# A change to a kernel

A Trainium2 kernel in raw Bass. Each change is traced through the code before it is run; then its result is given, and at the end why.

## The inputs

From the reference program:

~~~python
D_MODEL = 1024
BATCH = 1
SEQ = 512
DEPTH = 2
HEAD_DIM = 64
ROPE_DIMS = HEAD_DIM // 4
ROPE_THETA = 500000.0
Q_BLOCK = 128
CONV_W = 3
CONV_WIDTH = 512
DIFF_HEADS = 4
DIFF_V_DIM = 2 * HEAD_DIM
NSA_HEADS = 8
NSA_GROUPS = 2
NSA_HPG = NSA_HEADS // NSA_GROUPS
CMP_BLOCK = 32
CMP_STRIDE = 16
SEL_BLOCK = 64
SEL_TOPK = 16
N_LOCAL_SEL = 2
WINDOW = 512
PHI_HIDDEN = 128
BRANCH_WIDTH = 512
N_BRANCHES = 3
D_FF = 2816
ALPHA = (2 * DEPTH) ** 0.25
BETA = (8 * DEPTH) ** -0.25
LN_EPS = 1e-5
NEG = -1e30
BIG = 1e30
COL_SIZES = (CONV_WIDTH, CONV_WIDTH, CONV_WIDTH,
             DIFF_HEADS * 2 * HEAD_DIM, DIFF_HEADS * 2 * HEAD_DIM, DIFF_HEADS * DIFF_V_DIM,
             NSA_HEADS * HEAD_DIM, 6 * NSA_GROUPS * HEAD_DIM, N_BRANCHES * NSA_HEADS,
             N_BRANCHES * D_MODEL)
D_IN = sum(COL_SIZES)
SPLIT_POINTS = tuple(int(c) for c in np.cumsum(COL_SIZES)[:-1])
N_MIXERS = 2
N_A_LAYERS = (DEPTH + 1) // 2
N_B_LAYERS = DEPTH // 2
RMS_EPS = 1e-6
def setup_inputs(seed=0):
    out = dict(first_inputs(seed))
    for name, value in second_inputs(seed + 1).items():
        if name != "x":
            out[name + "_2"] = value
    return out
def setup_inputs(seed=0):
    import zlib
    import numpy as np
    out = dict(_drawn_inputs(seed))
    spreads = {}
    factors = {'diff_lambda': 2.957,
     'diff_subln': 6.569,
     'ffn_conv_b': 3.234,
     'a_gate_b_2': 8.0,
     'b_w1_2': 8.0,
     'b_w2_2': 8.0,
     'b_a0_2': 3.055,
     'b_a1_2': 3.023,
     'b_a2_2': 3.154,
     'b_gn_b_2': 8.0,
     'nsa_cmp_pos': 4.416,
     'a_conv_b_2': 3.256,
     'a_b_out_2': 3.48}
    for name, (base, spread) in spreads.items():
        noise = np.random.default_rng([zlib.crc32(name.encode()), seed]).standard_normal(out[name].shape)
        drawn = base * np.exp(spread * noise) if base else spread * noise
        out[name] = __import__('jax').numpy.asarray(drawn.astype(out[name].dtype))
    for name, factor in factors.items():
        out[name] = (out[name] * factor).astype(out[name].dtype)
    return out
~~~

## The kernel

This version passes the check below. Parts that the changes do not touch are left out, as marked.

~~~python
import concourse.bass as bass
from concourse import mybir
from concourse.alu_op_type import AluOpType as ALU
from contextlib import ExitStack
import math
import numpy as np
F32 = mybir.dt.float32
F32R = mybir.dt.float32r
ACT = mybir.ActivationFunctionType
AXX = mybir.AxisListType.X
P = 128
S = 512
D = 1024
KT = D // P
ST = S // P
DEPTH = 2
HD = 64
# ... lines 18 to 22 left out
NCMP = (S - CMP_BLOCK) // CMP_STRIDE + 1
DFF = 2816
FT = DFF // P
# ... lines 26 to 28 left out
SCALE = HD ** -0.5
RING = 4
# ... lines 31 to 42 left out
Z_AB, Z_AC, Z_AV, Z_DQ, Z_DK, Z_NQ, Z_KC, Z_VC, Z_KS, Z_KW = 0, 4, 8, 12, 16, 20, 24, 25, 26, 27
# ... lines 44 to 48 left out
ROPE_HALF = 8
VSG_N = 2 * P + 3 * NH
PCOL = {}
# ... lines 52 to 66 left out
MH, MT = 4, 2
# ... lines 68 to 73 left out
RC = S // P
QU = 4
CH = 64
NC = S // CH
RU = NC * KT // QU
U_WO = 8
SUB = 32
C_LRU_IN, C_LRU_GATE, C_LRU_OUT = 16, 4, 8
C_RKV, C_LORA, C_RWO = 24, 4, 8
# ... lines 83 to 94 left out
B_RWKV = B_K1 + C_MK
B_LORA = B_RWKV + RING
B_V = B_RWKV + KT + C_LORA
B_R = B_V + KT
# ... lines 99 to 103 left out
def n_split(c):
    if c < CPL:
        return c if c <= B_PHI else c - C_PHI
    return DEPTH * SPL + sum(min(max(c - b, 0), n) for b, n in SPLIT_RUNS)
HI0 = KT
SRC = {n: KT * i for i, n in enumerate(("lru_in", "lru_out", "q0", "o0", "up0", "rec", "rwo", "q1", "o1", "up1"))}
# ... lines 110 to 152 left out
def build(nc, a, out, stop=None):
    ctx = ExitStack()
    with ctx:
# ... lines 156 to 159 left out
        ps = ctx.enter_context(nc.psum_tensor("ps", [P, 8, 512], F32))
# ... lines 161 to 171 left out
        X, XL = over("X", 0, KT), over("X_lo", 0, KT, F32R)
        AH = over("source_hi", 8, KT, F32R)
        XH, XHF = AH, AH.bitcast(F32)
        Z = over("Z", 16, 28)
# ... lines 176 to 182 left out
        def tiles(*parts):
            return [t[:, i, :] for t in parts for i in range(t.shape[1])]
        SWAP = over("SWAP", 68, 2)
# ... lines 186 to 198 left out
        T = over("T", 8, KT)
        N, NL = over("N", 56, KT), over("N_lo", 56, KT, F32R)
# ... lines 201 to 207 left out
        VSG = sb("VSG", [P, ST, VSG_N])
# ... lines 209 to 213 left out
        PAR = sb("PAR", [P, NPAR])
# ... lines 215 to 219 left out
        AM = sb("AM", [P, 2, 4, 4])
# ... lines 221 to 223 left out
        def cst(name):
            c, n = CCOL[name]
            return CST[:, c:c + n]
# ... lines 227 to 230 left out
        used = sem("used")
        x_in = [sem(f"x_in{h}") for h in range(4)]
# ... lines 233 to 279 left out
        JUNK = sb("JUNK", [P, 1])
        MIXED = sb("MIXED", [P, KT, S])
# ... lines 282 to 293 left out
        VSGF = VSG[:].rearrange("p t n -> p (t n)")
# ... lines 295 to 297 left out
        MIX_G, MIX_V, MIX_R = Z[:, 16:24, :], MIXED, N
        BONUS = MIXED
        REC_HI, REC_LO = XL, NL
        KSQ, GROWTH = Z[:, 24:28, :], Z[:, 26:28, :]
        TW, TA_, TG = Y[0:HD, 8, :], Y[HD:P, 8, :], Y[:, 10, :]
        AR = over("AR", 8, 2 * KT).rearrange("p (a n) s -> p a n s", a=2)
        TURNING = [t.rearrange("p n s -> p (n s)").rearrange("p (l i c x) -> p l i c x", l=2, i=2, c=NC)
# ... lines 305 to 308 left out
        BH, KH, VH = [by_pair(t, 1) for t in TURNING[:3]]
        OUT_LOW = by_pair(TURNING[3], 0)
        def by_chunk(x):
            return x.rearrange("p (c t) -> p c t", c=NC)
# ... lines 313 to 319 left out
        SOLVE = Z[:, 24:28, :].rearrange("p k s -> p (k s)").rearrange("p (i s t) -> p i s t", i=2, s=SUB)
        DIAG = [t.rearrange("p (e n t) -> p e n t", e=2, n=KT)[:, e]
# ... lines 322 to 331 left out
        for L in range(2):
# ... lines 333 to 336 left out
            LANES.append(dict(
                g1=g1.rearrange("p (q a t) -> p q a t", q=QU, a=2), g2=g2.rearrange("p (q a t) -> p q a t", q=QU, a=2),
                bktok=bktok.rearrange("p (a i e c) -> p a i e c", a=2, i=QU // 2, e=2),
# ... lines 340 to 346 stand in the diff
        TOK_BK, TOK_V, KEY = twin(0, 0, 2 * P), ps[:, 0, 2 * P:4 * P], twin(0, 0, 2 * P)
# ... lines 348 to 355 left out
        def par2(name, i=0, n=None):
            c, m = P2COL[name]
            return PAR2[:, c + i:c + (m if n is None else i + n)]
        def cst2(name, i=0, n=None):
            c, m = C2COL[name]
            return CST2[:, c + i:c + (m if n is None else i + n)]
# ... lines 362 to 384 left out
        MEM_FACTOR, MEM_FACTOR_T = SOLVE_TMP[:, 0:S2], MS[:, 0, 0:2]
# ... lines 386 to 398 left out
        src_hi, src_lo = sem("src_hi"), sem("src_lo")
# ... lines 400 to 402 left out
        mix = sem("mix")
        rkv = sem("rkv")
# ... lines 405 to 407 left out
        kk = {k: sem(f"kk_{k}") for k in ("sum", "root", "cast", "done")}
        cum = sem("cum")
        rw = {k: sem(f"rw_{k}") for k in (
            "lora_a", "g2", "exp", "hat", "gram", "ext", "cut", "out0", "out1", "in", "solved", "back", "diag", "r", "prod", "bonus", "bv", "bias",
            "tr", "tok", "g1", "g1m", "x0", "xd", "xtd", "g2g", "g2m", "z", "zc", "xt1", "xt1c", "sh", "p", "pt", "ut", "utc",
            "kp",
            "y", "yc", "center", "sq", "var", "root", "yn", "yt", "out", "hi", "s")}
        D1 = nc.dram_tensor("diag_in", (2, RC, 2, QU // 2, 2, P, SUB), F32).ap()
        D2 = nc.dram_tensor("diag_out", (2, RC, KT // 2, 2, P, SUB), F32).ap()
# ... lines 417 to 422 stand in the diff
            for j in range(RING):
                sp.dma_start(ring[:, j, :], a["weights"][j]).then_inc(landed[j], 16)
                if j == 0:
                    for h in range(KT // 2):
                        two = slice(2 * h, 2 * h + 2)
                        sp.dma_start(X[:, two, :], a["x"][:, two, :]).then_inc(x_in[h], 16)
            sp.dma_start(CST[:], a["cst"]).then_inc(cst_in, 16)
            sp.dma_start(PAR2[:], a["par2"]).then_inc(par2_in, 16)
            def quads(first, end):
                with sp.Fori(first, end) as q:
                    for j in range(RING):
                        sp.wait_ge(used, q * RING + (j + 1 - RING))
# ... lines 435 to 446 stand in the diff
            for j in range(RING):
                sp.wait_ge(used, B_RWO - RING + j + 1)
# ... lines 449 to 455 stand in the diff
            for h in range(2):
                for i, n in enumerate((0, 4)):
                    sp.wait_ge(xr2, 6 * KT + 2 * h + i + 1)
                    sp.dma_start(out[:, n:n + 2, TOKENS[h]], X[:, n:n + 2, TOKENS[h]]).then_inc(out_done, 16)
            sp.wait_ge(out_done, 2 * KT // 2 * 16)
        @block.tensor
        def _(pe):
# ... lines 463 to 474 left out
            def w(j, k):
                return ring[:, j, k * P:k * P + P]
# ... lines 477 to 540 left out
            def product(split, j, bank, hi, lo, between={}):
                for k in range(KT):
                    weights_at(split, j, k)
                    if k in between:
                        between[k]()
                    ins = three(ps[:, bank, :], wh(j, k), wl(j, k), tile(hi, k), tile(lo, k), k == 0, k == KT - 1)
                ins.then_inc(used, 1)
# ... lines 548 to 623 left out
            def values(l, u):
                kind, qi, which = UNITS[u]
                if u == 0:
                    pe.wait_ge(cs_step, l * CS_STEPS + 2)
                elif U_CS <= u < U_SEL:
                    pe.wait_ge(cs_out, l * ST + u - U_CS + 1)
                else:
                    pe.wait_ge(at_out, l * NU + u)
                if kind == "diff":
                    for i in range(2):
                        copied(copy_at(l, u, i))
                        h, t = 2 * which + i, HEADS_BEFORE[u] + i
                        for kb in range(qi + 1):
                            ins = mm(ps[:, 6, i * P:i * P + P], PT[:, t % 4, kb * P:kb * P + P], DV[:, kb, h * P:h * P + P],
                                     start=(kb == 0), stop=(kb == qi))
                else:
                    copied(copy_at(l, u, 2))
                    copied(copy_at(l, u, 3))
                    for kb in range(qi + 1):
                        for g in range(NG):
                            c = kind * P + g * HD
                            ins = mm(ps[g * HD:g * HD + HD, 6, 0:2 * P], VSG[:, kb, c:c + HD], PT[:, 2 * g:2 * g + 2, kb * P:kb * P + P],
                                     start=(kb == 0), stop=(kb == qi))
                ins.then_inc(at_av, 1)
# ... lines 648 to 685 left out
                    ins = nc.tensor.transpose(ps[:, 6, kv * NB:kv * NB + NB], HB[:, kv, :], cst("ident")[0:NB, 0:NB])
# ... lines 687 to 710 left out
                        ins = nc.tensor.transpose(ps[0:NCMP, 4 + h // 4, (h % 4) * P:(h % 4) * P + P], CS[:, qi, h, :], cst("ident"))
# ... lines 712 to 741 left out
                            ins = nc.tensor.transpose(ps[:, 4 + c, t * P:t * P + P], YB[:, t, c, :], cst("ident"))
# ... lines 743 to 870 left out
            def tail(l):
# ... lines 872 to 875 left out
                def values(c):
                    half, j = c // RING, c % RING
                    pe.wait_ge(w_lo, n_split(B + c + half * C_MQ) + 1)
                    for t in range(2):
                        for e in range(2):
                            k, r = 2 * j + e, slice(e * 512, e * 512 + 512)
                            ins = three(ps[:, 6 - 2 * half + t, :], MNH[:, k, t * P:t * P + P], MNL[:, k, t * P:t * P + P],
                                        RH[:, j, r], RL[:, j, r], k == 0, k == KT - 1)
                    ins.then_inc(used, 1)
# ... lines 885 to 978 left out
            for c in range(C_LRU_GATE):
                half = c // 2
# ... lines 981 to 1016 left out
            def key_tile(n, first=0, end=KT):
                c = key_chunk(n)
                if first == 0:
                    arrived(c // RING, c % RING)
                for k in range(first, end):
                    ins = mm(ps[:, KEY_BANK[n], :], w(c % RING, k), MIX_K[:, k, :], start=(k == 0), stop=(k == KT - 1))
                if end == KT:
                    ins.then_inc(used, 1)
                return ins
# ... lines 1026 to 1038 stand in the diff
                pe.wait_ge(mix, k + 1)
                if k == 0:
                    pe.wait_ge(rkv, n + 1)
# ... lines 1042 to 1059 left out
            for k in range(KT):
                pe.wait_ge(mix, 2 * KT + k + 1)
# ... lines 1062 to 1066 left out
            for k in range(KT):
                pe.wait_ge(mix, 3 * KT + k + 1)
                ins = mm(ps[:, 6, :], w(1, k), MIX_G[:, k, :], start=(k == 0), stop=(k == KT - 1))
            ins.then_inc(used, 1)
# ... lines 1071 to 1077 stand in the diff
                    if n >= 3:
                        pe.wait_ge(lw, n - 2)
                        pe.wait_ge(la, 3 + n - 2)
                    mm(ps[:, 1 + n % 3, :], ring[0:HD, 2, n * P:n * P + P], TW, start=True, stop=True).then_inc(lora, 1)
                    ins = mm(ps[:, 4 + n % 3, :], ring[HD:P, 2, n * P:n * P + P], TA_, start=True, stop=True)
                    ins.then_inc(rw["lora_a"] if n < KT - 1 else used, 1)
# ... lines 1084 to 1093 stand in the diff
            key_tile(4, 0, 3)
            arrived(QL, 2)
            pe.wait_ge(la, 3)
            lora_tiles(0, 3)
            key_tile(4, 3, 5)
            lora_tiles(3, 5)
            key_tile(4, 5, 6)
            lora_tiles(5, KT)
            pe.wait_ge(rw["g2"], 1)
# ... lines 1103 to 1120 stand in the diff
            def diagonal_grams(n):
                pe.wait_ge(rw["hat"], n + 1)
                if n >= 1:
                    pe.wait_ge(rw["ext"], n)
                for c in range(NC):
                    own, t = slice(c % 2 * HD, c % 2 * HD + HD), slice(c * CH, c * CH + CH)
                    for h in range(2):
# ... lines 1128 to 1158 stand in the diff
            pe.wait_ge(src_lo, SRC["rec"] + KT)
            def bonus(n):
# ... lines 1161 to 1163 left out
                mm(ps[:, 4 + n % 2, :], cst2("ones"), TMP[n % 2], start=True, stop=True).then_inc(rw["bonus"], 1)
            for n in range(KT):
                c = B_R + n
                if n < RING:
# ... lines 1168 to 1174 stand in the diff
                c, L = u // 2, u % 2
                return LANES[L], QU * L, slice(c * CH, c * CH + CH), c
            def heads(first=0, end=QU // 2):
                for i in range(first, end):
                    for e, half in ((0, 0), (1, 1), (1, 0), (0, 1)):
                        own, far = [slice(x * HD, x * HD + HD) for x in (half, 1 - half)]
                        yield i, e, 1 - half, slice(e * HD, e * HD + HD), own, far
            def turn_tokens(u):
                B, n0, t, c = unit(u)
                for i in range(QU // 2):
                    x = slice(i * P, i * P + P)
                    for src, dst in zip(TURNING, (TOK_BK[:, 0, x], TOK_BK[:, 1, x], TOK_V[:, x])):
                        ins = nc.tensor.transpose(dst, src[:, u % 2, i, c, :], cst("ident"))
# ... lines 1188 to 1249 left out
            def outputs(u):
# ... lines 1251 to 1256 left out
                if c < NC - 1:
                    for pair in (0, 1):
                        for i, e, b, rows, own, far in heads(pair, pair + 1):
                            mm(NEXT[rows, b, i * HD:i * HD + HD], B["bktok"][own, 0, i, e, :], PU[own, 1, 2 * e + i, :], start=True, stop=False)
                        for i, e, b, rows, own, far in heads(pair, pair + 1):
                            ins = mm(NEXT[rows, b, i * HD:i * HD + HD], B["bktok"][own, 1, i, e, :], B["vtok"][own, i, e, :], start=False, stop=True)
                    ins.then_inc(rw["s"], 1)
            def turn_output(u):
                pe.wait_ge(rw["yn"], u + 1)
                TURNED = turned_at(u)[0]
                for i in range(QU // 2):
                    ins = nc.tensor.transpose(TURNED[:, i::QU // 2, :], YTOK[u % 2][:, 2 * i:2 * i + 2, :].rearrange("p e x -> p (e x)"), cst("ident"))
                ins.then_inc(rw["yt"], 1)
            def gate(u):
# ... lines 1271 to 1273 left out
                    pe.wait_ge(rw["out"], u)
                for q in range(QU):
                    for h in (0, HD):
                        mm(GATED[h:h + HD, q, :], G2W[:, (n0 + q) * P + h:(n0 + q) * P + h + HD], TG[:, t], start=True, stop=True)
            pe.wait_ge(rw["r"], 6)
            turn_tokens(0)
            bonus(KT - 2)
            pe.wait_ge(rw["r"], KT)
            decay_grams(0)
# ... lines 1283 to 1318 left out
        def _(act):
# ... lines 1320 to 1326 left out
                    round_chunk(quad + (j + 3) // RING, (j + 3) % RING)
# ... lines 1328 to 1334 stand in the diff
                for j in range(RING - 1):
                    round_chunk(quad, j)
            def squared(l, i, n):
                at = l * 2 + i
                if n == KT - 3:
                    av(JUNK[:], cst("eps"), ACT.Sqrt)
# ... lines 1341 to 1343 left out
                av(SQ[n % 2], X[:, n, :], ACT.Square).then_inc(ln["act"], 1)
            def layer_norm(l, i, bias, following):
                s, at = ln, l * 2 + i
                act.wait_ge(s["sums"], at * LN_SUMS + LN_MEAN)
                av(SQ[KT % 2][:, 0:P], ps[:, 7, 0:P], ACT.Square).then_inc(s["act"], 1)
                av(SQ[KT % 2][:, P:2 * P], ps[:, 7, 0:P], ACT.Copy).then_inc(s["act"], 1)
                act.wait_ge(s["dve"], at * LN_DVE + LN_VAR)
                av(RS[:, 0:P // 32], every_block(QSUM[:, P:2 * P]), ACT.Sqrt, bias=cst("eps")).then_inc(s["act"], 1)
                last_slot(following)
                if at == 2 * DEPTH - 1:
                    act.wait_ge(par2_in, 16)
                    for n in range(KT):
                        act.wait_ge(s["y"], at * KT + n + 1)
                        av(X[:, n, :], X[:, n, :], ACT.Identity, bias=par(bias, n, 1)).then_inc(xr2, 1)
                        if n >= 1:
                            av(SQX[:, n - 1, :], X[:, n - 1, :], ACT.Square).then_inc(rms_sq, 1)
                        act.wait_ge(xr2, n + 1)
                        av(AH[:, n, :], X[:, n, :], ACT.Copy, scale=par2("ln", n, 1)).then_inc(src_hi, 1)
                    av(SQX[:, KT - 1, :], X[:, KT - 1, :], ACT.Square).then_inc(rms_sq, 1)
# ... lines 1363 to 1383 left out
            for l in range(DEPTH):
# ... lines 1385 to 1392 left out
                def pairs(g):
# ... lines 1394 to 1399 left out
                    for h in (0, HD):
                        for a in (0, ROPE_HALF):
                            src, dst = h + a, h + ROPE_HALF - a
# ... lines 1403 to 1447 left out
                def exps(u, m):
                    W = (UNITS[u][1] + 1) * P
                    if m % 2 == 0:
                        act.wait_ge(at_max, 2 * (l * NU + u) + m // 2 + 1)
                    if m == 0 and u >= 2:
                        act.wait_ge(at_av, l * NU + u - 1)
                    ins = av(PROB[:, (u % 2) * 4 + m, 0:W], ps[:, m, 0:W], ACT.Exp, bias=AM[:, u % 2, 1, m:m + 1],
                             scale=SCALE, accum_out=AM[:, u % 2, 2, m:m + 1])
                    if m % 2:
                        ins.then_inc(at_exp, 1)
# ... lines 1458 to 1530 left out
                def up(i, first):
                    for e in range(2):
                        act.wait_ge(up_h, l * FT + i * 2 + (e + 1))
                        for v in range(2):
# ... lines 1535 to 1539 left out
                            av(T1[:, j, :], ps[:, j, :], ACT.Identity, bias=PAR[:, bass.ds(f + PCOL["up_b"][0], 1)],
                               scale=PAR[:, bass.ds(f + (PCOL["up_w"][0] + 2 * 2 * FT), 1)]).then_inc(up_a, 1)
# ... lines 1542 to 1612 left out
            def tail(l):
# ... lines 1614 to 1617 left out
                def values_copied(half):
                    for t in range(2):
                        av(MV[:, t, half * 512:half * 512 + 512], ps[:, 6 - 2 * half + t, :], ACT.Copy,
                           scale=MEM_FACTOR_T[:, t:t + 1]).then_inc(mv, 1)
# ... lines 1622 to 1637 left out
                def exps(qi):
                    act.wait_ge(m_max, l * ST + qi + 1)
                    if qi >= 2:
                        act.wait_ge(m_tr, l * 2 * ST + 2 * (qi - 1))
                    for h in range(MH):
                        ins = av(MP[:, qi % 2, h, :], ps[:, 2 * (qi % 2) + h // 2, (h % 2) * S2:(h % 2) * S2 + S2], ACT.Exp,
                                 bias=AM[:, qi % 2, 1, h:h + 1], scale=(MT * P) ** -0.5, accum_out=AM[:, qi % 2, 2, h:h + 1])
                    ins.then_inc(m_exp, 1)
# ... lines 1646 to 1755 left out
            def lru_gates(c):
                act.wait_ge(used, B_LRU + C_LRU_IN + c + 1)
                for b in range(4):
                    n = (c // 2) * 4 + b
                    av((T if c % 2 else Y)[:, n, :], ps[:, 4 * ((c + 1) % 2) + b, :], ACT.Sigmoid,
                       bias=par2("gate_b", (c % 2) * KT + n, 1)).then_inc(lru_gate, 1)
# ... lines 1762 to 1766 left out
            for half in range(2):
                tiles = range(4 * half, 4 * half + 4)
# ... lines 1769 to 1776 left out
                for n in tiles:
                    av(N[:, n, :], Y[:, n, :], ACT.Exp, scale=LRU[:, 1, n:n + 1]).then_inc(lru_ea, 1)
                    av(Y[:, n, :], Y[:, n, :], ACT.Exp, scale=LRU[:, 3, n:n + 1]).then_inc(lru_ea, 1)
                if half:
                    lru_out_high(2, 3)
                for n in tiles:
                    act.wait_ge(lru_dve, KT + 8 * half + n % 4 + 1)
                    av(Z[:, 8 + n, :], Z[:, 8 + n, :], ACT.Sqrt).then_inc(lru_m, 1)
# ... lines 1785 to 1792 left out
            act.dma_start(CST2[:, 0:NCST2], a["cst2"]).then_inc(cst2_in, 16)
            for n in range(KT):
                act.wait_ge(xr2, 3 * KT + n + 1)
                av(SQX[:, n, :], X[:, n, :], ACT.Square).then_inc(rms_sq, 1)
            root(7, 0, P)
            act.wait_ge(mq, 8)
            act.dma_start(D3, KEYS1).then_inc(keys_moved, 16)
            act.wait_ge(mix, KT)
            act.dma_start(D4, X).then_inc(x_saved, 16)
            def key_copied(n):
                act.wait_ge(used, B_RWKV + n + (C_LORA if n >= RING else 0) + 1)
                o = ps[:, (0, 1, 2, 3, 0, 3, 1, 2)[n], :]
                av(KH[n], by_chunk(o), ACT.Copy)
# ... lines 1806 to 1814 stand in the diff
            av(TW, ps[0:HD, 4, :], ACT.Tanh).then_inc(la, 1)
            act.wait_ge(used, B_LORA + 1)
            av(TA_, ps[HD:P, 5, :], ACT.Copy).then_inc(la, 1)
            av(JUNK[:], par2("rms_eps"), ACT.Sigmoid)
# ... lines 1819 to 1821 left out
            for n in range(KT):
                act.wait_ge(lora, 2 + n)
                av(T[:, n, :], ps[:, 1 + n % 3, :], ACT.Sigmoid, bias=par2("w0", n, 1)).then_inc(lw, 1)
# ... lines 1825 to 1828 left out
                av(VH[n], by_chunk(ps[:, 4 + n % 3, :]), ACT.Sigmoid, bias=par2("a0", n, 1)).then_inc(la, 1)
                if n == 4:
                    av(G2W, ring[:, 3, :], ACT.Copy).then_inc(rw["g2"], 1)
            def rec_high(*tiles):
# ... lines 1833 to 1848 stand in the diff
                av(MID[:, 1:3, n, :], MID[:, 1:3, n, :], ACT.Exp, scale=-K0)
                if n >= 2:
                    act.wait_ge(rw["hat"], n - 1)
                av(GROWTH[:, n % 2, :], T[:, n, :], ACT.Exp, scale=K0)
                av(T[:, n, :], T[:, n, :], ACT.Exp, scale=-K0)
                av(by_chunk(Y[:, 8 + n % 2, :]), VH[n], ACT.Identity, scale=par2("k_a", n, 1), bias=GB[:, n:n + 1]).then_inc(rw["exp"], 1)
# ... lines 1855 to 1861 stand in the diff
                    act.wait_ge(rw[f"out{n % 2}"], n // 2 * 16)
                for h in range(2):
                    for b in range(P // SUB):
                        rows = slice(b * SUB, b * SUB + SUB)
                        ins = av(STAGE[rows, n % 2, :, h, :], ps[rows, 6 + h, :].rearrange("p (c t) -> p c t", c=RC)[:, :, rows], ACT.Copy)
                ins.then_inc(rw["ext"], 1)
                act.wait_ge(rw["cut"], n + 1)
                g, b, i = n // QU, n % QU // 2, n % 2
                act.dma_start(D1[g, :, :, i, 1 - b].rearrange("c e p t -> p (c e) t"), STAGE[:, n % 2].rearrange("p c e t -> p (c e) t")).then_inc(rw[f"out{n % 2}"], 16)
            def solve_in(i):
                for j in range(2):
                    act.wait_ge(rw[f"out{j}"], (i + 1) * KT // 4 * 16)
# ... lines 1874 to 1904 stand in the diff
                round_chunk(REC_QUAD, n - 4)
            round_chunk(REC_QUAD + 1, 0)
# ... lines 1907 to 1931 stand in the diff
            def tokens_copied(u):
# ... lines 1933 to 1959 left out
            def output_squared(u):
                act.wait_ge(rw["center"], u + 1)
                av(YSQ, YTOK[u % 2], ACT.Square).then_inc(rw["sq"], 1)
            def output_root(u):
                act.wait_ge(rw["var"], u + 1)
                av(GN3, GN2, ACT.Sqrt, bias=par2("gn_eps"), scale=1.0 / HD).then_inc(rw["root"], 1)
            def output_high(u):
# ... lines 1967 to 1969 left out
                if u < 2 * (NC - 1):
                    ins.then_inc(rw["hi"], 1)
                else:
                    ins.then_inc(src_hi, QU)
# ... lines 1974 to 1980 stand in the diff
                if u >= 1:
# ... lines 1982 to 2009 left out
        def _(dve):
            v = nc.vector
            tt, ts, stt = v.tensor_tensor, v.tensor_scalar, v.scalar_tensor_tensor
            def remainder(lo, whole, hi, done, each=1):
                tt(lo, whole, hi, ALU.subtract).then_inc(done, each)
# ... lines 2015 to 2049 left out
            def whole_residual(l, i, ready, each, done):
# ... lines 2051 to 2053 left out
                for n in range(RING):
                    product = ps[:, n, :]
# ... lines 2056 to 2078 left out
                for n in range(RING, KT):
                    product, high = ps[:, n - RING, :], XHF[:, n, :]
# ... lines 2081 to 2147 left out
            v.tensor_copy(MASK[:, 0:P], cst("ident"))
            v.tensor_copy(MASK[:, P:2 * P], cst("maskneg")).then_inc(const_r, 1)
            for l in range(DEPTH):
# ... lines 2151 to 2187 left out
                for kv in range(2):
                    for half in range(2):
                        p0 = PCOL["pos"][0] + kv * CMP_BLOCK + half * CMP_STRIDE
                        for g in range(NG):
                            for odd in range(2):
                                r = slice(odd * HD, odd * HD + HD)
                                src = Z[r, Z_KC + kv, :] if g == odd else SWAP[r, kv, :]
# ... lines 2195 to 2560 left out
            for half in range(2):
                tiles = range(4 * half, 4 * half + 4)
# ... lines 2563 to 2625 left out
            def decay(n):
                dve.wait_ge(lw, n + 1)
                t = TMP[n % 2]
                v.tensor_tensor_scan(t, cst2("reset"), T[:, n, :], 0.0, ALU.mult, ALU.add)
                dve.drain()
                t4 = t.rearrange("p (c t) -> p c t", c=NC)
                v.tensor_copy(MID[:, 0:2, n, :], t4[:, :, CH // 2 - 1].unsqueeze(1).to_broadcast([P, 2, NC]))
                tt(MID[:, 2, n, :], t4[:, :, CH - 1], t4[:, :, CH // 2 - 1], ALU.subtract)
                tt(T[:, n, :].rearrange("p (c t) -> p c t", c=NC), t4, t4[:, :, CH // 2 - 1:CH // 2].to_broadcast([P, NC, CH]),
# ... lines 2635 to 2648 stand in the diff
                tt(a, a, ps[:, 4 + n % 2, :], ALU.mult).then_inc(kk["done"], 1)
                dve.wait_ge(rw["exp"], n + 1)
                tt(k, k, by_chunk(Y[:, 8 + n % 2, :]), ALU.mult)
                dve.drain()
                tt(b, VH[n], by_chunk(a), ALU.mult)
                tt(k, k, growth, ALU.mult)
                dve.drain()
                a4, e4 = [x.rearrange("p (c t) -> p c t", c=NC) for x in (a, T[:, n, :])]
                stt(a4[:, :, 1:CH], a4[:, :, 1:CH], -1.0, e4[:, :, 0:CH - 1], ALU.mult, ALU.mult)
                stt(a4[:, :, 0], a4[:, :, 0], -1.0, MID[:, 0, n, :], ALU.mult, ALU.mult)
# ... lines 2659 to 2665 stand in the diff
                stt(by_chunk(TMP[n % 2]), by_chunk(AR[:, 0, n, :]), par2("r_k", n, 1), KH[n], ALU.mult, ALU.mult).then_inc(rw["prod"], 1)
            def bonus_value(n):
                dve.wait_ge(rkv, 4 + KT + n + 1)
                dve.wait_ge(rw["bonus"], n + 1)
                tt(by_chunk(BONUS[:, n, :]), VH[n], by_chunk(ps[:, 4 + n % 2, :]), ALU.mult).then_inc(rw["bv"], 1)
            def solve(i, first, end):
                m = SOLVE[:, i]
                for s in range(first, end):
# ... lines 2674 to 2678 left out
                    tt(t, m[:, s, s + 1:SUB].unsqueeze(2).to_broadcast([P, rows, cols]),
                       m[:, s, 0:cols].unsqueeze(1).to_broadcast([P, rows, cols]), ALU.mult)
                    dve.drain()
                    ins = tt(m[:, s + 1:SUB, 0:cols], m[:, s + 1:SUB, 0:cols], t, ALU.add)
                    if s == SUB - 2:
# ... lines 2684 to 2689 stand in the diff
            solve(1, 0, 12)
            for n in range(KT):
# ... lines 2692 to 2695 left out
            def unit(u):
                c, L = u // 2, u % 2
                return LANES[L], QU * L, slice(c * CH, c * CH + CH), c
            def masked(u, src, ready, mask, dst, done):
# ... lines 2700 to 2702 left out
                tt(B[dst].rearrange("p (b q) a t -> p b q (a t)", b=2), src.rearrange("p b (q x) -> p b q x", q=2), m, ALU.mult).then_inc(rw[done], 1)
# ... lines 2704 to 2738 left out
            def output_low(u):
# ... lines 2740 to 2742 left out
                else:
                    dve.wait_ge(src_hi, HI0 + SRC["rwo"] + n0 + QU)
                ins = tt(out_of(3, u % 2, c), out_of(0, u % 2, c), four_heads(XHF[:, n0:n0 + QU, t]), ALU.subtract)
                if c == NC - 1:
                    ins.then_inc(src_lo, QU)
            def state(u):
# ... lines 2749 to 2754 left out
                tt(B["sh"], st, MID[:, 2, n0:n0 + QU, c:c + 1].to_broadcast([P, QU, HD]), ALU.mult).then_inc(rw["sh"], 1)
# ... lines 2756 to 2760 left out
            tt(MID[:, 2, :, 0:NC - 1], MID[:, 2, :, 0:NC - 1], MID[:, 1, :, 1:NC], ALU.mult)
            blocks_turned(1)
            for u in range(RU):
# ... lines 2764 to 2767 left out
                    variance(u - 1)
                if u + 2 < RU:
# ... lines 2770 to 2776 stand in the diff
                if u < 2 * (NC - 1):
# ... lines 2778 to 2784 left out
                if U_WO < u < U_WO + RING:
                    j = u - U_WO - 1
                    dve.wait_ge(w_hi, n_split(B_RWO) + j + 1)
# ... lines 2788 to 2800 left out
        def _(pool):
            def remainder(split, j):
                pool.wait_ge(w_hi_half, split + 1)
                nc.gpsimd.tensor_tensor(RL[:, j, FRONT], ring[:, j, FRONT], RH[:, j, FRONT].bitcast(F32), ALU.subtract).then_inc(w_lo_half, 1)
                pool.wait_ge(w_hi, split + 1)
                nc.gpsimd.tensor_tensor(RL[:, j, BACK], ring[:, j, BACK], RH[:, j, BACK].bitcast(F32), ALU.subtract).then_inc(w_lo, 1)
# ... lines 2807 to 2908 left out
def first_params(i, l):
    lam_init = 0.8 - 0.6 * math.exp(-0.3 * l)
    f = np.float32
    part = {
# ... lines 2913 to 2944 left out
def second_params(i):
    f = np.float32
    part = {
# ... lines 2948 to 2955 left out
def second_constants():
# ... lines 2957 to 2960 left out
    part = {
# ... lines 2962 to 2967 left out
def constants():
# ... lines 2969 to 2981 left out
    part = {
# ... lines 2983 to 3005 left out
~~~

## The check

Each version is built for the chip and then run in the instruction-level simulator with its race detector on. The run must end, and the outputs must be finite and agree with the reference within bounds. A version can fail by a data race, a semaphore race, a deadlock, NaN or inf, wrong values, a read of memory that it has not written, or a refusal by the build. The simulator fills memory that was never written with NaN and refuses most reads of bytes that still belong to an earlier tile.

## Change 1, to the kernel above

~~~diff
--- before.py
+++ after.py
@@ -340,7 +340,8 @@
                 vtok=vtok.rearrange("p (i e c) -> p i e c", i=QU // 2, e=2), xt=xt.rearrange("p (q t) -> p q t", q=QU),
                 x0=BLOCKS[L], xd=BLOCKS[2 + L],
                 sh=CSF[:, L * QU * HD:(L + 1) * QU * HD].rearrange("p (q i) -> p q i", q=QU)))
-        ROWS = VSGF[:, 0:P]
+        ROWS = [VSGF[:, 0:P], VSGF[:, P:2 * P]]
+        ROWS_BANK, V_BANK = (7, 0), (3, 1, 2, 0)
         STATE = PAR[:, 0:KT * HD].rearrange("p (n i) -> p n i", n=KT)
         def twin(first, lo, hi):
             return ps[:, first:first + 2, lo:hi]
@@ -417,6 +418,7 @@
         D3 = nc.dram_tensor("mem_keys", (P, KT, S2), F32).ap()
         D4 = nc.dram_tensor("residual", (P, KT, S), F32).ap()
         x_saved, x_back = x_in[1], x_in[2]
+        SOLVED_BACK = ((rw["back"], 16), (x_in[3], 32))
         block = ctx.enter_context(nc.Block())
         @block.sync
         def _(sp):
@@ -435,12 +437,14 @@
                         sp.dma_start(ring[:, j, :], a["weights"][bass.ds(q * RING + j, 1)]
                                      .rearrange("a p c -> (a p) c")).then_inc(landed[j], 16)
             quads(1, B_RWO // RING)
-            sp.wait_ge(rw["diag"], 2 * NC * 16)
-            sp.wait_ge(rw["back"], 32)
-            for c in range(NC):
-                for h in range(2):
-                    sp.dma_start(DIAG[c][h * HD:h * HD + HD, QU:2 * QU, :],
-                                 D2[1, c // 2, :, h, c % 2 * CH:c % 2 * CH + CH].rearrange("n p t -> p n t")).then_inc(rw["diag"], 16)
+            for i in range(2):
+                sp.wait_ge(*SOLVED_BACK[i])
+                if i == 1:
+                    sp.wait_ge(rw["diag"], 2 * NC * 16)
+                for c in range(NC):
+                    for h in range(2):
+                        sp.dma_start(DIAG[c][h * HD:h * HD + HD, i * QU:i * QU + QU, :],
+                                     D2[i, c // 2, :, h, c % 2 * CH:c % 2 * CH + CH].rearrange("n p t -> p n t")).then_inc(rw["diag"], 16)
             sp.wait_ge(used, B_R + KT)
             sp.dma_start(X, D4).then_inc(x_back, 16)
             sp.wait_ge(rw["tok"], 6)
@@ -449,7 +453,7 @@
                 for part in range(4):
                     cols = slice(part * D // 4, part * D // 4 + D // 4)
                     if j or part:
-                        sp.wait_ge(rw["back"], 32 + (3 * j + part) * 16)
+                        sp.wait_ge(rw["back"], 16 + (3 * j + part) * 16)
                     done = landed[j] if part == 3 else rw["back"]
                     sp.dma_start(ring[:, j, cols], a["weights"][B_RWO + j][:, cols]).then_inc(done, 16)
             quads(B_RWO // RING + 1, N_CHUNKS // RING)
@@ -1026,13 +1030,13 @@
             def head_sums(bank, n, src):
                 o = NHR - 2 - 2 * n
                 for b in range(ST):
-                    ins = mm(ps[b * 32:b * 32 + 32, bank, 0:P].rearrange("p (c t) -> p c t", c=2), cst2("sel", o, 32), src[:, 2 * b:2 * b + 2, :], start=(n == 0), stop=(n == KT - 1))
+                    ins = mm(ps[b * 32:b * 32 + 32, bank, 0:P].rearrange("p (c t) -> p c t", c=2), cst2("sel", o, 32), src[:, 2 * b:2 * b + 2, :], start=(n % RING == 0), stop=(n % RING == RING - 1))
                 return ins
             def head_cast(bank, n):
                 for b in range(ST):
                     for e in range(2):
                         own = b * 32 + 2 * n + e
-                        ins = mm(ps[e * HD:e * HD + HD, bank, b * P:b * P + P], cst("ident")[:, own:own + 1].to_broadcast([P, HD]), ROWS,
+                        ins = mm(ps[e * HD:e * HD + HD, bank, b * P:b * P + P], cst("ident")[:, own:own + 1].to_broadcast([P, HD]), ROWS[n // RING],
                                  start=True, stop=True)
                 return ins
             def key_step(k, n):
@@ -1071,7 +1075,7 @@
             pe.wait_ge(cst2_in, 16)
             pe.wait_ge(rkv, 4 + RING)
             for n in range(RING):
-                ins = head_sums(7, n, by_chunk(KSQ[:, n, :]))
+                ins = head_sums(ROWS_BANK[0], n, by_chunk(KSQ[:, n, :]))
             ins.then_inc(kk["sum"], 1)
             def lora_tiles(first, end):
                 for n in range(first, end):
@@ -1084,10 +1088,12 @@
             def value_tile(n, first=0, end=KT):
                 c = B_V + n
                 if first == 0:
-                    pe.wait_ge(rkv, 4 + KT if 1 <= n < RING else KT + n + 1)
+                    pe.wait_ge(rkv, 4 + (KT if 1 <= n < RING else 6 if n == 0 else RING + n + 1))
+                    if n == 3:
+                        pe.wait_ge(kk["root"], 3)
                     arrived(c // RING, c % RING)
                 for k in range(first, end):
-                    ins = mm(ps[:, c % 4, :], w(c % RING, k), MIX_V[:, k, :], start=(k == 0), stop=(k == KT - 1))
+                    ins = mm(ps[:, V_BANK[n % RING], :], w(c % RING, k), MIX_V[:, k, :], start=(k == 0), stop=(k == KT - 1))
                 if end == KT:
                     ins.then_inc(used, 1)
                 return ins
@@ -1103,18 +1109,14 @@
             key_tile(4, 6, 7).then_inc(used, 1)
             key_tile(4, 7)
             pe.wait_ge(lw, KT)
-            for n in range(5, KT):
-                key_tile(n)
-            pe.wait_ge(mix, 5 * KT)
-            value_tile(0, 0, 4)
-            pe.wait_ge(rkv, 4 + KT)
-            for n in range(RING, KT):
-                ins = head_sums(7, n, by_chunk(KSQ[:, n % RING, :]))
-            ins.then_inc(kk["sum"], 1)
-            value_tile(0, 4)
             pe.wait_ge(la, 3 + KT)
-            pe.wait_ge(kk["root"], 2)
+            def late_sums(n):
+                pe.wait_ge(rkv, 4 + n + 1)
+                ins = head_sums(ROWS_BANK[1], n, by_chunk(KSQ[:, n % 2, :]))
+                if n != 6:
+                    ins.then_inc(kk["sum"], 1)
             def kk_cast(n):
+                pe.wait_ge(kk["root"], 2 * (n // RING) + 2)
                 if n >= 2:
                     pe.wait_ge(kk["done"], n - 1)
                 head_cast(4 + n % 2, n).then_inc(kk["cast"], 1)
@@ -1128,31 +1130,40 @@
                         rows = slice(h * HD, h * HD + HD)
                         ins = mm(ps[own, 6 + h, t], BH[n][rows, c, :], AR[rows, 1, n, t], start=True, stop=True)
                 ins.then_inc(rw["gram"], 1)
+            key_tile(5)
+            late_sums(4)
             kk_cast(0)
             kk_cast(1)
-            value_tile(1)
+            key_tile(6)
+            late_sums(5)
+            diagonal_grams(0)
             kk_cast(2)
-            diagonal_grams(0)
-            value_tile(2, 0, 4)
+            key_tile(7, 0, 4)
             kk_cast(3)
             diagonal_grams(1)
-            value_tile(2, 4)
+            key_tile(7, 4)
+            late_sums(6)
+            diagonal_grams(2)
+            pe.wait_ge(mix, 5 * KT)
+            value_tile(0, 0, 4)
+            late_sums(7)
+            diagonal_grams(3)
+            value_tile(0, 4)
             kk_cast(4)
-            diagonal_grams(2)
-            value_tile(3, 0, 4)
             kk_cast(5)
-            diagonal_grams(3)
-            value_tile(3, 4)
+            value_tile(1)
             kk_cast(6)
             diagonal_grams(4)
-            value_tile(4, 0, 4)
+            value_tile(2, 0, 4)
             kk_cast(7)
             diagonal_grams(5)
-            value_tile(4, 4)
+            value_tile(2, 4)
             diagonal_grams(6)
-            value_tile(5, 0, 4)
+            value_tile(3, 0, 4)
             diagonal_grams(7)
-            value_tile(5, 4)
+            value_tile(3, 4)
+            value_tile(4)
+            value_tile(5)
             value_tile(6)
             value_tile(7)
             pe.wait_ge(src_hi, HI0 + SRC["rec"] + KT)
@@ -1168,7 +1179,7 @@
                     pe.wait_ge(rkv, 2 * KT + n + 1)
                 else:
                     pe.wait_ge(rw["r"], n - RING + 1)
-                product(n_split(c), c % RING, c % 4, REC_HI, REC_LO)
+                product(n_split(c), c % RING, V_BANK[n % RING], REC_HI, REC_LO)
                 if n >= 2:
                     bonus(n - 2)
             def unit(u):
@@ -1328,7 +1339,7 @@
             def last_slot(quad):
                 round_chunk(quad, RING - 1)
             def unit_slot(j):
-                act.wait_ge(rw["back"], 32 + (3 * j + 3) * 16)
+                act.wait_ge(rw["back"], 16 + (3 * j + 3) * 16)
                 round_chunk(B_RWO // RING, j)
             def round_run(quad, before):
                 act.wait_ge(used, before)
@@ -1806,9 +1817,9 @@
                 av(AR[:, 1, n, :], o, ACT.Copy, scale=par2("k_k", n, 1))
                 if n == 0:
                     act.wait_ge(keys_moved, 16)
-                if n == RING:
-                    act.wait_ge(kk["sum"], 1)
-                av(KSQ[:, n % RING, :], o, ACT.Square, scale=par2("k_k", n, 1)).then_inc(rkv, 1)
+                if n >= RING:
+                    act.wait_ge(kk["sum"], max(n - 4, 1))
+                av(KSQ[:, n if n < RING else n % 2, :], o, ACT.Square, scale=par2("k_k", n, 1)).then_inc(rkv, 1)
             for n in range(RING):
                 key_copied(n)
             act.wait_ge(lora, 1)
@@ -1833,16 +1844,11 @@
                 for n in tiles:
                     act.wait_ge(mix, 5 * KT + n + 1)
                     av(REC_HI[:, n, :], N[:, n, :], ACT.Copy).then_inc(src_hi, 1)
+            def rows_root(half):
+                act.wait_ge(kk["sum"], 3 * half + 1)
+                av(ROWS[half], ps[:, ROWS_BANK[half], 0:P], ACT.Sqrt).then_inc(kk["root"], 1)
+            rows_root(0)
             act.wait_ge(x_saved, 32)
-            key_copied(4)
-            rec_high(0, 1, 2, 3)
-            key_copied(5)
-            rec_high(4, 5, 6, 7)
-            key_copied(6)
-            key_copied(7)
-            act.wait_ge(kk["sum"], 2)
-            av(ROWS, ps[:, 7, 0:P], ACT.Sqrt).then_inc(kk["root"], 1)
-            av(JUNK[:], par2("rms_eps"), ACT.Exp)
             def exps(n):
                 act.wait_ge(cum, n + 1)
                 av(MID[:, 0, n, :], MID[:, 0, n, :], ACT.Exp, scale=K0)
@@ -1855,7 +1861,7 @@
             def values(n):
                 act.wait_ge(used, B_V + n + 1)
                 act.wait_ge(rw["hat"], n + 1)
-                av(VH[n], by_chunk(ps[:, (B_V + n) % 4, :]), ACT.Copy).then_inc(rkv, 1)
+                av(VH[n], by_chunk(ps[:, V_BANK[n % RING], :]), ACT.Copy).then_inc(rkv, 1)
             def diagonal(n):
                 act.wait_ge(rw["gram"], n + 1)
                 if n >= 2:
@@ -1874,31 +1880,40 @@
                 for c in range(RC):
                     act.dma_start(SOLVE[c * P // RC:(c + 1) * P // RC, i].rearrange("p s t -> p (s t)"),
                                   D1[i, c].rearrange("e i b (k s) t -> (e i b k) (s t)", k=P // SUB)).then_inc(rw["in"], 16)
+            REC_QUAD = B_R // RING
+            key_copied(4)
             exps(0)
+            rec_high(0, 1)
             exps(1)
+            key_copied(5)
+            rec_high(2, 3)
+            exps(2)
+            rec_high(4, 5)
+            key_copied(6)
+            diagonal(0)
+            exps(3)
+            rec_high(6, 7)
+            diagonal(1)
+            key_copied(7)
+            rows_root(1)
+            exps(4)
+            diagonal(2)
+            diagonal(3)
+            exps(5)
             values(0)
-            exps(2)
-            exps(3)
-            diagonal(0)
+            exps(6)
+            solve_in(0)
             values(1)
-            exps(4)
-            diagonal(1)
-            exps(5)
-            diagonal(2)
+            diagonal(4)
+            exps(7)
+            diagonal(5)
             values(2)
-            exps(6)
-            diagonal(3)
-            solve_in(0)
-            exps(7)
-            diagonal(4)
+            diagonal(6)
+            diagonal(7)
             values(3)
-            diagonal(5)
-            diagonal(6)
-            values(4)
-            diagonal(7)
             act.wait_ge(rw["in"], RC * 16)
             solve_in(1)
-            REC_QUAD = B_R // RING
+            values(4)
             round_chunk(REC_QUAD, 0)
             for n in range(5, KT):
                 values(n)
@@ -1907,25 +1922,20 @@
             def solved(i):
                 act.wait_ge(rw["solved"], i + 1)
                 act.dma_start(D2[i].rearrange("c n h (b s) t -> (c n h b) (s t)", b=P // SUB),
-                              SOLVE[:, i].rearrange("p s t -> p (s t)")).then_inc(rw["back"], 16)
-            def diagonals():
-                act.wait_ge(rw["back"], 16)
-                for c in range(NC):
-                    for h in range(2):
-                        act.dma_start(DIAG[c][h * HD:h * HD + HD, 0:QU, :],
-                                      D2[0, c // 2, :, h, c % 2 * CH:c % 2 * CH + CH].rearrange("n p t -> p n t")).then_inc(rw["diag"], 16)
+                              SOLVE[:, i].rearrange("p s t -> p (s t)")).then_inc(SOLVED_BACK[i][0], 16)
             def bias(n):
                 act.wait_ge(rw["bv"], n + 1)
                 av(BONUS[:, n, :], BONUS[:, n, :], ACT.Identity, bias=par2("gn_b", n, 1)).then_inc(rw["bias"], 1)
             solved(0)
             round_chunk(REC_QUAD + 1, 1)
-            diagonals()
             round_chunk(REC_QUAD + 1, 2)
             av(JUNK[:], par2("rms_eps"), ACT.Sqrt)
             round_chunk(REC_QUAD + 1, 3)
-            for n in range(4):
+            for n in range(2):
                 bias(n)
             solved(1)
+            for n in range(2, 4):
+                bias(n)
             def unit(u):
                 c, L = u // 2, u % 2
                 return LANES[L], QU * L, slice(c * CH, c * CH + CH)
@@ -1974,7 +1984,8 @@
             tokens_copied(0)
             below_copied(0)
             inverse_copied(0)
-            act.wait_ge(rw["back"], 32)
+            act.wait_ge(*SOLVED_BACK[0])
+            act.wait_ge(*SOLVED_BACK[1])
             for u in range(RU):
                 after = u + 1 < RU
                 right_copied(u)
@@ -2635,14 +2646,20 @@
                    ALU.subtract).then_inc(cum, 1)
             for n in range(KT):
                 decay(n)
+            def rows_inverse(half):
+                dve.wait_ge(kk["root"], 2 * half + 1)
+                ts(ROWS[half], ROWS[half], 1e-12, None, ALU.max)
+                dve.drain()
+                v.reciprocal(ROWS[half], ROWS[half]).then_inc(kk["root"], 1)
+            def rec_low(*tiles):
+                for n in tiles:
+                    dve.wait_ge(src_hi, HI0 + SRC["rec"] + n + 1)
+                    remainder(REC_LO[:, n, :], N[:, n, :], REC_HI[:, n, :].bitcast(F32), src_lo)
+            rows_inverse(0)
             for n in range(KT):
-                dve.wait_ge(src_hi, HI0 + SRC["rec"] + n + 1)
-                remainder(REC_LO[:, n, :], N[:, n, :], REC_HI[:, n, :].bitcast(F32), src_lo)
-            dve.wait_ge(kk["root"], 1)
-            ts(ROWS, ROWS, 1e-12, None, ALU.max)
-            dve.drain()
-            v.reciprocal(ROWS, ROWS).then_inc(kk["root"], 1)
-            for n in range(KT):
+                if n == RING:
+                    rec_low(0, 1, 2, 3)
+                    rows_inverse(1)
                 k, a, b = KH[n], AR[:, 1, n, :], BH[n]
                 growth = by_chunk(GROWTH[:, n % 2, :])
                 dve.wait_ge(kk["cast"], n + 1)
@@ -2659,7 +2676,7 @@
                 tt(b, b, growth, ALU.mult).then_inc(rw["hat"], 1)
             def r_hat(n):
                 dve.wait_ge(used, B_R + n + 1)
-                tt(AR[:, 0, n, :], ps[:, (B_R + n) % 4, :], T[:, n, :], ALU.mult).then_inc(rw["r"], 1)
+                tt(AR[:, 0, n, :], ps[:, V_BANK[n % RING], :], T[:, n, :], ALU.mult).then_inc(rw["r"], 1)
                 dve.drain()
                 if n >= 2:
                     dve.wait_ge(rw["bonus"], n - 1)
@@ -2684,6 +2701,7 @@
                         ins.then_inc(rw["solved"], 1)
                     else:
                         dve.drain()
+            rec_low(4, 5, 6, 7)
             dve.wait_ge(rw["in"], RC * 16)
             solve(0, 0, SUB - 1)
             dve.wait_ge(rw["in"], 2 * RC * 16)
@@ -2770,7 +2788,8 @@
                     blocks_turned(u + 2)
                 if after:
                     if u == 0:
-                        dve.wait_ge(rw["back"], 32)
+                        dve.wait_ge(*SOLVED_BACK[0])
+                        dve.wait_ge(*SOLVED_BACK[1])
                     masked(u + 1, DECAY, "g1", "mask1", "g1", "g1m")
                 if u >= 1:
                     normed(u - 1)
~~~

### Trace

**Step 1. Hunks in order.**
- `ROWS` becomes two slices of `VSGF`; new `ROWS_BANK = (7, 0)` and `V_BANK = (3, 1, 2, 0)`.
- `SOLVED_BACK` splits the two solver write-backs over `rw["back"]` and `x_in[3]`.
- SP now issues both halves of the `DIAG` loads; the `rw["back"]` base falls from 32 to 16.
- `head_sums` start/stop goes by `n % RING`; `head_cast` reads `ROWS[n // RING]`.
- The first sums use bank 7 by name. `value_tile` gets new waits and banks.
- `late_sums`, a root wait in `kk_cast`, and a new PE order of key tiles, casts, grams and values.
- r products move to `V_BANK[n % RING]`.
- ACT: `unit_slot` base, `KSQ` slots and `kk["sum"]` waits, `rows_root`, bank in `values`, new issue order, `diagonals()` removed, waits by `SOLVED_BACK`.
- DVE: `rows_inverse`, `rec_low`, loop order, `r_hat` bank, `SOLVED_BACK` waits.

**Step 2. `rw["back"]` and `x_in[3]`.** `solved(0)` brings back to 16. The x load left `x_in[3]` at 16, and `solved(1)` takes it to 32. SP waits for both before the weight parts, so the part j=0, part=0 raises back to 32, and part 1 waits 16+16=32. `unit_slot(0)` waits 16+48=64, the three partial parts. `x_in` slots 1 and 2 are taken by `x_saved` and `x_back`; slot 3 is not among them. The counts agree. `rw["diag"]` has 16 loads per half, and SP waits 2·8·16=256 between halves, as before.

**Step 3. The two half sums.** Is any group of sums broken by another matmul? The first half accumulates n=0..3 in bank 7, start at 0, stop at 3. The second half runs n=4..7 in bank 0. Key 4 had bank 0, and `late_sums(4)` waits `rkv` 9, which is `key_copied(4)`. Between `late_sums(4)` and `late_sums(7)` PE writes banks 3, 1, 2 (keys 5, 6, 7), 3 (value 0), 4/5 and 6/7. Bank 0 is left alone. Rows of the other half come out as 0, go to 1e-12 and then 1e12, which is finite; times a zero of the identity column it adds 0.

**Step 4. `KSQ` slots.** Key 4 goes to slot 0 after sum 1; key 5 to slot 1 after sum 1; key 6 to slot 0 after sum 2 (`late_sums(4)`); key 7 to slot 1 after sum 3. `GROWTH` is `Z[:, 26:28]`, that is KSQ slots 2 and 3, first written by `exps(0)` after `key_copied(4)` has waited for sum 1. `solve_in(0)` writes Z 24 and 25 after `rows_root(1)`, which waits sum 3·1+1=4. All closed by those waits.

**Step 5. `kk["root"]`.** Could `rows_root(1)` give the count that `rows_inverse(0)` should? It needs sum 4, which PE reaches after `kk_cast(0)` waits root 2. So the order is 1, 2, 3, 4. Bank 7 is written by `diagonal_grams(0)` after root 2, hence after the bank was read.

**Step 6. Deadlock.** Follow the three queues. ACT `exps(2)` needs hat 1; DVE needs cast 1 and exp 1; PE needs root 2 and `key_copied(4)`, all ahead. `key_copied(6)` needs sum 2 and key tile 6, which PE reaches after `kk_cast(1)`. `diagonal(1)` needs gram 2: `kk_cast(3)` needs done 2, and `exps(1)` is ahead. `rows_root(1)` needs `late_sums(7)`: hat 3 from `exps(2)`, ext 2 from `diagonal(1)`, `rkv` 12 from `key_copied(7)`, all ahead. Then `kk_cast(4)` needs root 4; DVE reaches `rows_inverse(1)` after n=3, which needs `exps(3)`, and `rec_low(0..3)`, whose `rec_high` lies ahead. Last trips: `exps(7)` needs hat 6, `diagonal(7)` needs gram 8 with hat 8 and ext 7. No cycle in the printed lines.

**Step 7. Value banks.** Value 0 in bank 3 waits `rkv` 10, key 5 copied. Values 1 and 2 in banks 1 and 2 wait 12, keys 6 and 7 copied. Value 3 in bank 0 waits root 3 as well, so `rows_root(1)` has read. Value 7, bank 0, waits `rkv` 16, which is `values(3)`. All key copies precede `values(0)` on ACT, so `rkv` keeps its meaning.

**Step 8. r banks.** n=0..3 wait `rkv` 17+n, which is `values(4+n)` in the same bank. n=4..7 wait `rw["r"]` n−3. So n=4 goes to bank 3, n=5 to 1, n=6 to 2, n=7 to bank 0. `r_hat` reads the same banks.

**Step 9. What follows the r products on PE?** The next printed lines are `pe.wait_ge(rw["r"], 6)` and `turn_tokens(0)`. `turn_tokens` transposes into `TOK_BK = twin(0, 0, 2 * P)`, which is `ps[:, 0:2, 0:256]`, and into `TOK_V = ps[:, 0, 2 * P:4 * P]`. Together these overwrite all of bank 0 and half of bank 1. Count 6 means `r_hat(0)` to `r_hat(5)` are done. That frees banks 3 (n=4) and 1 (n=5), but bank 0 now holds r product n=7, whose reader is `tt(AR[:, 0, n, :], ps[:, V_BANK[n % RING], :], ...)` with n=7, raising the count to 8. With the old `c % 4` the four tiles 4..7 took banks in rotation from `B_R % 4`; if that is 0, tiles 6 and 7 sat in 2 and 3 and the wait for 6 covered banks 0 and 1. The permutation moves tile 7 into bank 0, and the wait stays at 6.

**Step 10. Does anything else order them?** The loop's last `bonus(5)` can depend at most on the product of tile 5; `bonus(KT - 2)` and `pe.wait_ge(rw["r"], KT)` come after `turn_tokens(0)`. The `turn_tokens` body shows no wait before its transposes. The weights of r tile 7 landed before its product. PE's own order puts the transposes after product 7, but DVE's read of product 7 waits only for `used`. DVE reaches it after `r_hat(6)` and its later operations, while PE needs only count 6. Nothing orders the PE write of bank 0 against the DVE read. The Trainium skill's PSUM page says that a TensorE write and a VectorE read of one bank and quadrant at once is a collision, with wrong data. Here the bytes are the same too.

**Step 11. Remaining places.** Whether `VSGF[:, P:2 * P]` is used by a left-out alias cannot be seen. `REC_HI` still follows the wait on `x_saved`, and each `rec_low` tile waits `src_hi`. `exps(0)` writes `Y[:, 8, :]` over `TW` and `TA_` after key tile 4 has ended, which PE issues after the last lora tile.

**Step 12. Weighing.** Semaphore counts and queue order hold up through the new schedule, so the run should get as far as the r products. There the unordered pair of step 9 is present on every schedule: PE transposes into bank 0 against DVE's read of r tile 7. Wrong values would be its consequence, but the race detector is expected to meet the race first. The forecast is a data race.

Verdict before the run: it fails with a data race (chance of passing: 4 in 100).

### Result

The version failed with a data race.

~~~text
PsumBankConflict: PSUM bank conflict (core 0): DVE READ(ps) and the earlier PE WRITE(ps) both use PSUM bank 0, partitions 0-31, and nothing orders them: the earlier instruction is PE instruction #11953 and engine DVE is only synchronized with PE instructions through #11946.
Prior Instruction I-11979 :  PE Matmult out=[dt.float32@ps_set+384:[[4096, 128], [1, 128]]] in=[dt.float32@CST_set:[[1785, 128], [1, 128]], dt.float32@Z_54_set+9216:[[14336, 128], [1, 128]]] start_tensor_calc=True stop_tensor_calc=True is_transpose=True tile_size=(128, 128) tile_position=(0, 0)  update:S[rw_tr]++1
Current Instruction I-24774 : DVE TensorTensor wait:S[used]>=464 out=[dt.float32@AR_96_set+3584:[[8192, 128], [1, 512]]] in=[dt.float32@ps_set:[[4096, 128], [1, 512]], dt.float32@T_82_set+3584:[[4096, 128], [1, 512]]] op=AluOpType.mult  update:S[rw_r]++1
~~~

## Trying a fix

Step 9 found this fault. PE #11953, of the transposes headed by turn_tokens(0), writes bank 0 while DVE I-24774, r_hat(7) waiting `used` 464, reads it. With tile 7 in bank 0, the repair must order turn_tokens(0) behind rw["r"] KT. Moving it keeps `V_BANK` and the wait's proven place behind `bonus(KT - 2)`.

~~~diff
--- before.py
+++ after.py
@@ -1287,8 +1287,7 @@
                     for h in (0, HD):
                         mm(GATED[h:h + HD, q, :], G2W[:, (n0 + q) * P + h:(n0 + q) * P + h + HD], TG[:, t], start=True, stop=True)
-            pe.wait_ge(rw["r"], 6)
-            turn_tokens(0)
             bonus(KT - 2)
             pe.wait_ge(rw["r"], KT)
+            turn_tokens(0)
             decay_grams(0)
             bonus(KT - 1)
~~~

Count 8 comes from the read of r tile 7, so all four banks are read before PE transposes. `bonus(KT - 2)` likely needs only the product of `r_hat(6)` and an earlier bonus value, neither of which needs turned tokens, so no cycle should arise. No count changes. The main remaining risk is a second fault in left-out aliases, such as `VSGF[:, P:2 * P]` or the memory behind `DIAG`, which SP now loads. Chance of passing: 84 in 100.

The patched version passed the check.

The pass confirms that with `turn_tokens(0)` behind `rw["r"]` KT the run is clean and the values agree; the patched version was not run on a chip. It cures the fault. In PE's queue the transposes now come after `bonus(KT - 2)`, and they wait for the last two reads. With tile 7 in bank 0, the wait for the last read is needed. Raising the 6 to `KT` in place is another possible repair, but rests on left-out DVE lines. The forecast's "likely" on `bonus(KT - 2)` also guessed at left-out lines.

## Why change 1 failed

A wait by count covers a PSUM bank only if the last reader of that bank is among the counted reads or ordered before one of them. Otherwise something else must order that reader before the next write. `TOK_BK` and `TOK_V` fill bank 0 and half of bank 1. Before the change `c % 4`, with `B_R` a multiple of four, put r tiles 6 and 7 in banks 2 and 3, so a count of 6 was enough. `V_BANK` puts r tile 7 in bank 0, and its read in `r_hat(7)` raises the count to 8, but the wait before `turn_tokens(0)` stayed at 6. On a chip the PSUM page gives a collision error and wrong data for such overlap, and an earlier write would replace the product.

The trace in hindsight. The forecast was right, by the true cause. Step 9 decided it, and step 10 closed the other orderings.

Step 3 is false in "Between `late_sums(4)` and `late_sums(7)` PE writes banks 3, 1, 2 (keys 5, 6, 7)": `key_tile(5)` is issued before `late_sums(4)`, so of the keys only 6 and 7, banks 1 and 2, fall between. Bank 0 stays untouched all the same.

Step 9's conditional on `B_R % 4` is settled by `used>=464`: 464 − 8 = 456, remainder 0. The patched version keeps the banks and counts of the change, so its pass supports steps 2 to 8 in the simulator, apart from the sentence of step 3 named above. Step 11 left the `VSGF` alias open on left-out lines; the pass reported no fault there.

To carry over. When a change permutes the PSUM banks of a run of tiles, recheck each later wait with a fixed count against the banks that the next writer fills, including waits outside the changed hunks.
